# A change to a kernel

A Trainium2 kernel in Tile for eight cores. Each change is traced through the code before it is run; then its result is given, and at the end why.

## The inputs

From the reference program:

~~~python
D_MODEL = 2048
BATCH = 1
SEQ = 256
DEPTH = 1
CHUNK = 64
BLOCK_Q = 128
FOX_HEADS = 8
FOX_HEAD_DIM = 128
FOX_WIDTH = FOX_HEADS * FOX_HEAD_DIM
RET_HEADS = 8
RET_QK_DIM = 128
RET_V_DIM = 128
RET_QK_WIDTH = RET_HEADS * RET_QK_DIM
RET_V_WIDTH = RET_HEADS * RET_V_DIM
N_BRANCHES = 2
MEM_TOKENS = 256
MEM_HEADS = 4
MEM_HEAD_DIM = 128
MEM_WIDTH = MEM_HEADS * MEM_HEAD_DIM
PEER_HEADS = 8
PEER_NKEYS = 128
PEER_QUERY_DIM = 256
PEER_TOPK = 16
N_EXPERTS = PEER_NKEYS * PEER_NKEYS
PEER_TOKEN_BLOCK = 128
ROPE_BASE = 10000.0
EPS = 1e-6
IN_SPLIT_SIZES = (FOX_WIDTH, FOX_WIDTH, FOX_WIDTH, FOX_HEADS, RET_QK_WIDTH, RET_QK_WIDTH, RET_V_WIDTH, RET_V_WIDTH, N_BRANCHES * D_MODEL)
N_IN = sum(IN_SPLIT_SIZES)
kernel_name = 'hybrid_fox_retention_peer_block'
_drawn_inputs = setup_float32
def setup_float32(seed: int = 0) -> dict:
    key = jax.random.key(0)
    ks = jax.random.split(key, 24)
    f32 = jnp.float32
    L = DEPTH
    def nrm(k, shape, scale):
        return jax.random.normal(k, shape, f32) * scale
    def gain(k, n):
        return 1.0 + 0.02 * jax.random.normal(k, (L, n), f32)
    return {
        'x': nrm(ks[0], (BATCH, SEQ, D_MODEL), 1.0),
        'mem': nrm(ks[1], (BATCH, MEM_TOKENS, D_MODEL), 1.0),
        'ln_mix_g': gain(ks[2], D_MODEL),
        'w_in': nrm(ks[3], (L, D_MODEL, N_IN), D_MODEL ** -0.5),
        'b_forget': jax.random.uniform(ks[4], (L, FOX_HEADS), f32, 1.0, 6.0),
        'fox_q_norm_g': gain(ks[5], FOX_HEAD_DIM),
        'fox_k_norm_g': gain(ks[6], FOX_HEAD_DIM),
        'ret_norm_g': gain(ks[7], RET_V_WIDTH),
        'w_fox_up': nrm(ks[8], (L, FOX_WIDTH, D_MODEL), FOX_WIDTH ** -0.5),
        'w_ret_up': nrm(ks[9], (L, RET_V_WIDTH, D_MODEL), RET_V_WIDTH ** -0.5),
        'w_out': nrm(ks[10], (L, D_MODEL, D_MODEL), D_MODEL ** -0.5),
        'ln_mem_g': gain(ks[11], D_MODEL),
        'mem_norm_g': gain(ks[12], D_MODEL),
        'w_mq': nrm(ks[13], (L, D_MODEL, MEM_WIDTH), D_MODEL ** -0.5),
        'w_mkv': nrm(ks[14], (L, D_MODEL, 2 * MEM_WIDTH), D_MODEL ** -0.5),
        'mem_q_norm_g': gain(ks[15], MEM_HEAD_DIM),
        'mem_k_norm_g': gain(ks[16], MEM_HEAD_DIM),
        'w_mo': nrm(ks[17], (L, MEM_WIDTH, D_MODEL), MEM_WIDTH ** -0.5),
        'ln_ffn_g': gain(ks[18], D_MODEL),
        'w_peer_q': nrm(ks[19], (L, D_MODEL, PEER_HEADS * PEER_QUERY_DIM), D_MODEL ** -0.5),
        'peer_sub_keys': nrm(ks[20], (L, PEER_HEADS, 2, PEER_NKEYS, PEER_QUERY_DIM // 2), (PEER_QUERY_DIM // 2) ** -0.5),
        'peer_u': nrm(ks[21], (L, N_EXPERTS, D_MODEL), D_MODEL ** -0.5),
        'peer_v': nrm(ks[22], (L, N_EXPERTS, D_MODEL), 0.5),
    }
def setup_float32(seed=0):
    import zlib
    import numpy as np
    out = dict(_drawn_inputs(seed))
    spreads = {}
    factors = {'fox_q_norm_g': 3.803,
     'fox_k_norm_g': 4.058,
     'ret_norm_g': 2.78,
     'ln_mem_g': 5.513,
     'mem_norm_g': 4.335,
     'mem_q_norm_g': 5.488,
     'mem_k_norm_g': 4.537,
     'ln_ffn_g': 6.226}
    for name, (base, spread) in spreads.items():
        noise = np.random.default_rng([zlib.crc32(name.encode()), seed]).standard_normal(out[name].shape)
        drawn = base * np.exp(spread * noise) if base else spread * noise
        out[name] = jnp.asarray(drawn.astype(out[name].dtype))
    for name, factor in factors.items():
        out[name] = (out[name] * factor).astype(out[name].dtype)
    return out
def setup_inputs():
    return {k: jnp.asarray(v).astype(jnp.bfloat16) for k, v in setup_float32(0).items()}
~~~

## The kernel

This version passes the check below. Parts that the changes do not touch are left out, as marked.

~~~python
import math
import numpy as np
import concourse.bass as bass
from concourse import mybir
from concourse.masks import make_identity
BF = mybir.dt.bfloat16
F16 = mybir.dt.float16
F32 = mybir.dt.float32
U32 = mybir.dt.uint32
AF = mybir.ActivationFunctionType
OP = mybir.AluOpType
AX = mybir.AxisListType
ALL = ("core_a", "core_b", "hbm")
RG = [list(range(8))]
EPS = 1e-6
NEG = -1e30
def input_shard_spec():
    return {
        "w_fox_up": (None, None, ALL),
        "w_ret_up": (None, None, ALL),
        "w_out": (None, None, ALL),
        "w_mo": (None, None, ALL),
# ... lines 23 to 35 left out
def _tables():
# ... lines 37 to 54 left out
    for c in range(8):
        hs[c, :, c % 2] = 128.0 * EPS / 2048.0
    return cs.astype(np.float16), dec.astype(np.float16), sel, hs
def kernel(tc, ins, outs):
    nc = tc.nc
    V, S, G, T = nc.vector, nc.scalar, nc.gpsimd, nc.tensor
    pid = nc.partition_id()
    cs_np, dec_np, sel_np, hs_np = _tables()
    cs_d = nc.inline_tensor(cs_np, name="cs_tab")
# ... lines 64 to 66 left out
    ET = mybir.EngineType
# ... lines 68 to 74 left out
    ):
        def B(shape, dt=BF):
            return blk.tile(shape, dt, name="b", tag="b")
        def PS(shape, dt=F32):
            return pp.tile(shape, dt, name="p", tag="p")
        def O(shape, dt, name):
            return one.tile(shape, dt, name=name)
        def AG(shape, dt, name):
            return big.tile(shape, dt, name=name, tag="ag")
        def F2(shape, dt=F32):
            return rot.tile(shape, dt, name="f2", tag="f2", bufs=5)
        def F1(shape, dt=F32):
            return rot.tile(shape, dt, name="f1", tag="f1", bufs=10)
        def bc(ap, shape):
            return ap.to_broadcast(shape)
        class Exchange:
            def __init__(self, outs_, marks=None):
                self.marks, self.waited = marks, 0
                self.outs = [o if isinstance(o, bass.AP) else o[:] for o in outs_]
                self.cm = tc.collective(replica_groups=RG, shared_outs=self.outs, sems=len(outs_))
                self.cc = self.cm.__enter__()
                self.inc = []
            def send(self, src, **kw):
                j = len(self.inc)
                self.inc.append(self.cc.remote_dma_broadcast_einops(self.outs[j], src, remote_sem=self.cc.sems[j], **kw))
                if j + 1 in (self.marks or [len(self.outs)]):
                    while self.waited <= j:
                        w = self.waited
                        self.cc.wait_inc(self.cc.sems[w], self.inc[w], acquire=[self.outs[w]])
                        self.waited += 1
                if j + 1 == len(self.outs):
                    self.cm.__exit__(None, None, None)
        GATHER = dict(repeat="R p f -> S p R f")
        ROWS = dict(repeat="R p f -> S (R p) f")
# ... lines 109 to 111 left out
        def after_sends():
            gate_on[0] = G.memset(tick[:], 0.0)
        def load(dst, src):
            d = nc.sync.dma_start(dst, src)
            if gate_on[0] is not None:
                tc.add_manual_dep(d.ins, gate_on[0].ins.name, mybir.DependencyInfo(
                    mybir.DependencyClass.Sync, mybir.DependencyReason.DATA), reason="paced load")
                gate_on[0] = None
            return d
        HT = 128
# ... lines 122 to 136 left out
        o1 += [scr[:, x, h] for x in range(2) for h in range(2)]
        ex = Exchange(o1, marks=range(1, len(o1) + 1))
        S.preload_act_table_set("natural_log_exp_and_others")
        vt0 = O([16, 128], BF, "vt0")
        S.dma_start(vt0[:], ins["ln_mix_g"][0, :].rearrange("(k p) -> k p", p=128))
        NV = 11
# ... lines 143 to 149 left out
        bfg = O([128, 1], BF, "bfg")
        S.dma_start(bfg[:], bc(ins["b_forget"][0:1, 0:1], [128, 1]))
        xb = [B([128, 2048]) for _ in range(2)]
        for t in range(2):
            load(xb[t][:], ins["x"][0, 128 * t:128 * t + 128, :])
        w_in = ins["w_in"]
        def wrows(ap, halves=(0, 1)):
            ts_ = []
            for h in halves:
                t = B([128, 8, 256])
                load(t[:], ap(1024 * h).rearrange("(k p) n -> p k n", p=128))
                ts_.append(t)
            return ts_
        FF, GL = 3072, 7176
        off_a = pid * 896 + (pid // 4) * 8
        off_b = pid * 896 + ((pid + 5) // 8) * 8 + 384
        wA, wB = [], []
        for q in range(4):
            for ws, off, n in ((wA, off_a, 384), (wB, off_b, 512)):
                t = B([128, 4, n])
                load(t[:], w_in[0, 512 * q:512 * q + 512, bass.ds(off, n)].rearrange("(k p) n -> p k n", p=128))
                ws.append(t)
        def gate_half(br, h):
            t = B([128, 8, 256])
            load(t[:], w_in[0, 1024 * h:1024 * h + 1024, bass.ds(pid * 256 + GL + 2048 * br, 256)]
                 .rearrange("(k p) n -> p k n", p=128))
            return t
        w_g1 = [gate_half(1, 0)]
        w_ff = O([128, 16], BF, "w_ff")
        load(w_ff[:], w_in[0, :, bass.ds(pid + FF, 1)].rearrange("(k p) n -> p (k n)", p=128))
        w_g1.append(gate_half(1, 1))
        cst = F1([128, 2, 256], F16)
        load(cst[:], cs_d[:, :, :])
        dec = O([128, 384], F16, "dec")
        load(dec[:], dec_d[bass.ds(pid, 1), :, :].rearrange("o p f -> p (o f)"))
        def up_w(nm):
            t = B([128, 8, 256])
            load(t[:], ins[nm][0].rearrange("(k p) n -> p k n", p=128))
            return t
        idf = O([128, 128], F32, "idf")
        make_identity(nc, idf[:])
        idb = O([128, 128], BF, "idb")
        V.tensor_copy(idb[:], idf[:])
        idh = O([128, 128], F16, "idh")
        V.tensor_copy(idh[:], idf[:])
        ones = O([128, 128], BF, "ones")
        G.memset(ones[:], 1.0)
        epsc = O([128, 3], F32, "epsc")
        G.memset(epsc[:, 0:1], EPS)
        G.memset(epsc[:, 1:2], 128.0 * EPS * EPS)
        G.memset(epsc[:, 2:3], 0.0)
        tri = O([128, 256], BF, "tri")
        G.memset(tri[:], 1.0)
        G.affine_select(out=tri[:, 0:128], in_=tri[:, 0:128], compare_op=OP.is_ge, fill=0.0, base=0,
                        pattern=[[1, 128]], channel_multiplier=-1)
        negm = O([128, 128], BF, "negm")
        G.memset(negm[:], 0.0)
        G.affine_select(out=negm[:], in_=negm[:], compare_op=OP.is_ge, fill=NEG, base=0,
                        pattern=[[-1, 128]], channel_multiplier=1)
        swp = O([128, 128], F16, "swp")
        V.tensor_copy(swp[:, 0:64], idf[:, 64:128])
        V.tensor_copy(swp[:, 64:128], idf[:, 0:64])
        c8 = O([8, 128], F32, "c8")
        G.memset(c8[:], 1.0 / 2048.0)
        c8e = O([8, 1], F32, "c8e")
        G.memset(c8e[:], 128.0 * EPS / 2048.0)
        hsel = O([128, 128], F16, "hsel")
        G.memset(hsel[:], 0.0)
        for l in range(2):
            G.affine_select(out=hsel[:].rearrange("p (h a) -> p h a", a=16), in_=hsel[:].rearrange("p (h a) -> p h a", a=16),
                            compare_op=OP.not_equal, fill=1.0, base=-8 * l, pattern=[[-1, 8], [0, 16]], channel_multiplier=1)
        part = B([128, 8, 256], F16)
        G.memset(part[:], 0.0)
        iota = O([128, 128], F16, "iota")
        G.iota(iota[:], [[1, 128]], base=0, channel_multiplier=0, allow_small_or_imprecise_dtypes=True)
        p0 = PS([128, 16], BF)
        T.transpose(p0[:], vt0[:], idb[0:16, 0:16])
        g_mix = O([128, 16], F32, "g_mix")
        V.tensor_copy(g_mix[:], p0[:])
        def xp_unit(src, gain, res, t, h, kb=8):
            pt = PS([128, 8, 128], BF)
            for k in range(8):
                m = T.transpose(pt[:, k, :], src[t][:, 1024 * h + 128 * k:1024 * h + 128 * k + 128], idb[:])
            V.tensor_tensor(res[h][:, :, 128 * t:128 * t + 128], pt[:],
                            bc(gain[:, 8 * h:8 * h + 8].unsqueeze(2), [128, 8, 128]), OP.mult)
            return m
        def sumsq(src, nm):
            ssq = O([128, 2], F32, nm + "_ssq")
            for t in range(2):
                junk = B([128, 2048])
                S.activation(junk[:], src[t][:], AF.Square, accum_out=ssq[:, t:t + 1])
            return ssq
        def rowstats(ssq, nm):
            R = O([128, 2], F32, nm + "_R")
            V.tensor_scalar(R[:], ssq[:], 1.0 / 2048.0, EPS, OP.mult, OP.add)
            ln = O([128, 2], F32, nm + "_ln")
            S.activation(ln[:], R[:], AF.Ln)
            rs = O([128, 2], F32, nm + "_rs")
            S.activation(rs[:], ln[:], AF.Exp, scale=-0.5)
            pR = PS([128, 256])
            for t in range(2):
                T.matmul(pR[:, 128 * t:128 * t + 128], bc(R[:, t:t + 1], [128, 128]), idf[:], start=True, stop=True)
            eR = F1([128, 256])
            V.tensor_scalar(eR[:], pR[:], 128.0 * EPS, None, OP.mult)
            return rs, eR, pR
        def kx(a, k):
            return a[k // 8][:, k % 8, :]
        def projT(ps, w, act):
            for k in range(16):
                r = T.matmul(ps, w(k), kx(act, k), start=k == 0, stop=k == 15)
            return r
        def projN(ps, w, act, t):
            for k in range(16):
                T.matmul(ps, kx(act, k)[:, 128 * t:128 * t + 128], w(k), start=k == 0, stop=k == 15)
        def col(w):
            return lambda k: w[:, k, :]
        def rsqrt(dst, src, scale=1.0, bias=None):
            l = rot.tile(list(dst.shape), F32, name="rsl", tag="rsl%d" % math.prod(dst.shape[1:]),
                         bufs=1 if math.prod(dst.shape[1:]) > 256 else 2)
            S.activation(l[:], src, AF.Ln, scale=scale, bias=epsc[:, 2:3] if bias is None else bias)
            S.activation(dst, l[:], AF.Exp, scale=-0.5)
        xg = [B([128, 8, 256], F16) for _ in range(2)]
        for t in range(2):
            for h in range(2):
                xp_unit(xb, g_mix, xg, t, h)
        ssq = sumsq(xb, "x")
        p_w = [PS([128, 2, 256]) for _ in range(4)]
        def proj_quad(q):
            for j in range(7):
                for k in range(4):
                    w = wA[q][:, k, 128 * j:128 * j + 128] if j < 3 else wB[q][:, k, 128 * j - 384:128 * j - 256]
                    T.matmul(p_w[j // 2][:, j % 2, :], w, kx(xg, 4 * q + k), start=q + k + j % 2 == 0,
                             stop=q + k == 6 and (j % 2 == 1 or j == 6))
        proj_quad(0)
        proj_quad(1)
        pv = PS([128, NV], BF)
        T.transpose(pv[:], vt[:], idb[0:NV, 0:NV])
        rstd, eR, pR = rowstats(ssq, "x")
        lnb = F1([128, 256])
        S.activation(lnb[:], pR[:], AF.Ln)
        rstd_b = O([128, 256], F32, "rstd_b")
        S.activation(rstd_b[:], lnb[:], AF.Exp, scale=-0.5)
        vT = O([128, NV], F32, "vT")
        V.tensor_copy(vT[:], pv[:])
        V.tensor_scalar(vT[:, 1:2], vT[:, 1:2], math.sqrt(128.0), None, OP.mult)
        g_fq, g_fk, g_ret, g_mq, g_mk = (vT[:, j:j + 1] for j in range(5))
        g_memn, g_lm, g_ffn = vT[:, 5:7], vT[:, 7:9], vT[:, 9:11]
        proj_quad(2)
        proj_quad(3)
        for j in range(7):
            (S.copy if j // 2 % 2 else V.tensor_copy)(part[:, bass.ds((pid * 7 + j) % 8, 1), :], p_w[j // 2][:, j % 2:j % 2 + 1, :])
        ex.send(part[:], **A2A)
        after_sends()
        w_g0 = [gate_half(0, h) for h in range(2)]
        w_ru = up_w("w_ret_up")
        w_fu = up_w("w_fox_up")
        mo_ = F1([128, 2, 256], BF)
        load(mo_[:], ins["mem"][0].rearrange("(t p) n -> p t n", p=128))
        w_mk = F2([128, 2, 512], BF)
        load(w_mk[:], ins["w_mkv"][0, :, 0:512].rearrange("(k p) n -> p k n", p=128))
        w_mv = F2([128, 2, 512], BF)
        load(w_mv[:], ins["w_mkv"][0, :, 512:1024].rearrange("(k p) n -> p k n", p=128))
        def head(j):
            return rx[:, bass.ds((pid + j + 1) // 8 + j, 1), :].rearrange("p o t -> p (o t)")
        p_ff = PS([128, 2])
        for t in range(2):
            projN(p_ff[:, t:t + 1], lambda k: w_ff[:, k:k + 1], xg, t)
        zf = O([128, 2], F32, "zf")
        V.tensor_tensor(zf[:], p_ff[:], rstd[:], OP.mult)
        bff = O([128, 1], F32, "bff")
        V.tensor_copy(bff[:], bfg[:])
        V.tensor_scalar(zf[:], zf[:], bff[:, 0:1], None, OP.add)
        az = O([128, 2], F32, "az")
        S.activation(az[:], zf[:], AF.Abs)
        S.activation(az[:], az[:], AF.Exp, scale=-1.0)
        S.activation(az[:], az[:], AF.Ln, bias=1.0)
        nlf = O([128, 2], F32, "nlf")
        V.tensor_scalar(nlf[:], zf[:], -1.0, 0.0, OP.mult, OP.max)
        V.tensor_tensor(nlf[:], nlf[:], az[:], OP.add)
        nh = O([128, 2, 2], F16, "nh")
        V.tensor_copy(nh[:, 0, :], nlf[:])
        V.tensor_tensor(nh[:, 1, :], nlf[:], nh[:, 0, :], OP.subtract)
        rqk16 = O([128, 2, 256], F16, "rqk16")
        def rot_in(j):
            q16 = F1([128, 256], F16)
            V.tensor_tensor(q16[:], head(3 + j), rstd_b[:], OP.mult)
            return q16
        def rot_out(j, q16):
            p_rr = PS([128, 256])
            T.matmul(p_rr[:], swp[:], q16[:], start=True, stop=True)
            t1 = F1([128, 256])
            G.tensor_tensor(t1[:], q16[:], cst[:, 0, :], OP.mult)
            t2 = F1([128, 256])
            V.tensor_tensor(t2[:], p_rr[:], cst[:, 1, :], OP.mult)
            V.tensor_tensor(rqk16[:, j, :], t1[:], t2[:], OP.add)
        def softmax(p_s, out16, nm):
            mx = O([128, 1], F32, nm + "_mx")
            V.reduce_max(mx[:], p_s, axis=AX.X)
            V.tensor_scalar(mx[:], mx[:], -1.0, None, OP.mult)
            z = O([128, 1], F32, nm + "_z")
            S.activation(out16, p_s, AF.Exp, bias=mx[:, 0:1], accum_out=z[:])
            V.reciprocal(z[:], z[:])
            V.tensor_scalar(out16, out16, z[:, 0:1], None, OP.mult)
        P16 = O([128, 384], F16, "P16")
        def fox_logits(t):
            n = 128 * (t + 1)
            p_s = PS([128, n])
            T.matmul(p_s[:], qkn[:, 0, 128 * t:128 * t + 128], qkn[:, 1, 0:n], start=True, stop=False)
            for hl in range(2):
                for u in range(t + 1):
                    T.matmul(p_s[:, 128 * u:n], bc(nh[:, hl, u:u + 1], [128, 128]), tri[:, 0:n - 128 * u],
                             start=False, stop=False)
            T.matmul(p_s[:, 128 * t:n], idb[:], negm[:], start=False, stop=True)
            return p_s
        gt = [F2([128, 2, 256]) for _ in range(2)]
        p_g = {}
        def gate_mm(br, w, nt, h):
            if h == 0:
                p_g[br, nt] = PS([128, 256])
            for k in range(8):
                m = T.matmul(p_g[br, nt][:], w[h][:, k, 128 * nt:128 * nt + 128], xg[h][:, k, :],
                             start=h + k == 0, stop=h + k == 8)
            if h == 1:
                V.tensor_tensor(gt[br][:, nt, :], p_g[br, nt][:], rstd_b[:], OP.mult)
            return m
        for nt in range(2):
            gate_mm(1, w_g1, nt, 0)
        sqk = F1([128, 2, 256], BF)
        for j in range(2):
            S.activation(sqk[:, j, :], head(j), AF.Square)
        q16 = [rot_in(j) for j in range(2)]
        gate_mm(1, w_g1, 0, 1)
        p_ss = PS([128, 2, 256])
        T.matmul(p_ss[:], ones[:], sqk[:], start=True, stop=True)
        ssk = F2([128, 2, 256])
        V.tensor_tensor(ssk[:], p_ss[:], bc(eR[:].unsqueeze(1), [128, 2, 256]), OP.add)
        rqk = F2([128, 2, 256])
        rsqrt(rqk[:], ssk[:])
        zg = F1([128, 256])
        G.tensor_tensor(zg[:], head(6), rstd_b[:], OP.mult)
        for j in range(2):
            rot_out(j, q16[j])
        p_rv = PS([128, 2, 128], F16)
        p_fv = PS([128, 2, 128], F16)
        for t in range(2):
            T.transpose(p_rv[:, t, :], head(5)[:, 128 * t:128 * t + 128], idh[:])
        for t in range(2):
            T.transpose(p_fv[:, t, :], head(2)[:, 128 * t:128 * t + 128], idh[:])
        rvm = O([128, 2], F32, "rvm")
        rv16 = O([128, 2, 128], F16, "rv16")
        V.reduce_sum(rvm[:], p_rv[:], axis=AX.X)
        V.tensor_scalar(rvm[:], rvm[:], 1.0 / 128.0, None, OP.mult)
        for t in range(2):
            V.tensor_scalar(rv16[:, t, :], p_rv[:, t, :], rvm[:, t:t + 1], rstd[:, t:t + 1], OP.subtract, OP.mult)
        gate_mm(1, w_g1, 1, 1)
        qkn = O([128, 2, 256], F16, "qkn")
        V.scalar_tensor_tensor(qkn[:, 0, :], head(0), g_fq, rqk[:, 0, :], OP.mult, OP.mult)
        V.scalar_tensor_tensor(qkn[:, 1, :], head(1), g_fk, rqk[:, 1, :], OP.mult, OP.mult)
        p_a = PS([128, 384])
        T.matmul(p_a[:, 0:256], rqk16[:, 1, 0:128], rqk16[:, 0, :], start=True, stop=True)
        T.matmul(p_a[:, 256:384], rqk16[:, 1, 128:256], rqk16[:, 0, 128:256], start=True, stop=True)
        att = O([128, 384], F16, "att")
        V.tensor_tensor(att[:], p_a[:], dec[:], OP.mult)
        gate_mm(0, w_g0, 0, 0)
        p_s0, p_s1 = fox_logits(0), fox_logits(1)
        p_y = PS([128, 256])
        T.matmul(p_y[:], rv16[:, 0, :], att[:, 0:256], start=True, stop=False)
        T.matmul(p_y[:, 128:256], rv16[:, 1, :], att[:, 256:384], start=False, stop=True)
        fv16 = O([128, 2, 128], F16, "fv16")
        for t in range(2):
            S.activation(fv16[:, t, :], p_fv[:, t, :], AF.Copy, scale=rstd[:, t:t + 1])
        ysq = F1([128, 256], BF)
        S.activation(ysq[:], p_y[:], AF.Square)
        gate_mm(0, w_g0, 1, 0)
        p_v = PS([128, 256])
        T.matmul(p_v[:], ones[:], ysq[:], start=True, stop=True)
        softmax(p_s0[:], P16[:, 0:128], "fox0")
        yr = F1([128, 256])
        rsqrt(yr[:], p_v[:], scale=1.0 / 128.0, bias=epsc[:, 0:1])
        zc = F1([128, 256])
        G.tensor_scalar(zc[:], zg[:], -80.0, None, OP.max)
        S.activation(zc[:], zc[:], AF.Exp, scale=-1.0)
        S.activation(zc[:], zc[:], AF.Ln, bias=1.0)
        S.activation(zc[:], zc[:], AF.Exp, scale=-1.0)
        softmax(p_s1[:], P16[:, 128:384], "fox1")
        sg = F1([128, 256])
        V.scalar_tensor_tensor(sg[:], zg[:], g_ret, zc[:], OP.mult, OP.mult)
        o_ret = O([128, 256], F16, "o_ret")
        V.tensor_tensor(yr[:], yr[:], sg[:], OP.mult)
        V.tensor_tensor(o_ret[:], p_y[:], yr[:], OP.mult)
        ex.send(o_ret[:], **GATHER)
        gate_mm(0, w_g0, 0, 1)
        p_pt = PS([128, 384], F16)
        for u in range(3):
            T.transpose(p_pt[:, 128 * u:128 * u + 128], P16[:, 128 * u:128 * u + 128], idh[:])
        PT = O([128, 384], F16, "PT")
        V.tensor_copy(PT[:], p_pt[:])
        p_o = PS([128, 256])
        T.matmul(p_o[:], fv16[:, 0, :], PT[:, 0:256], start=True, stop=False)
        T.matmul(p_o[:, 128:256], fv16[:, 1, :], PT[:, 256:384], start=False, stop=True)
        o_fox = O([128, 256], F16, "o_fox")
        S.copy(o_fox[:], p_o[:])
        ex.send(o_fox[:], **GATHER)
        S.activation(gt[1][:], gt[1][:], AF.Sigmoid)
        after_sends()
        xo = F1([128, 2, 256], BF)
        load(xo[:], ins["x"][0, :, bass.ds(pid * 256, 256)].rearrange("(t p) n -> p t n", p=128))
        hs = O([8, 2], F32, "hs")
        load(hs[:], hs_d[bass.ds(pid, 1), :, :].rearrange("o p f -> p (o f)"))
        def out_ap(r):
            return ins["w_out"][0, r:r + 1024, :]
        w_out = wrows(out_ap)
        w_mq = B([128, 2, 512])
        load(w_mq[:], ins["w_mq"][0].rearrange("(k p) n -> p k n", p=128))
        w_mo = B([128, 4, 256])
        load(w_mo[:], ins["w_mo"][0].rearrange("(r p) n -> p r n", p=128))
        gate_mm(0, w_g0, 1, 1)
        for nt in range(2):
            S.activation(gt[0][:, nt, :], gt[0][:, nt, :], AF.Sigmoid)
        S.preload_act_table_set("natural_log_exp_and_others")
        def colsums(sq, n):
            p_q = PS([128, n])
            for nt in range(2):
                T.matmul(p_q[:], ones[:], sq[nt], start=nt == 0, stop=nt == 1)
            row_ = F1([1, n])
            S.copy(row_[:], p_q[0:1, :])
            return row_
        p_m = PS([128, 2, 256], BF)
# ... lines 478 to 481 left out
        for nt in range(2):
            V.tensor_scalar(mgo[:, nt, :], p_m[:, nt, :], g_memn[:, nt:nt + 1], None, OP.mult)
        msq = F1([128, 2, 256], BF)
        S.activation(msq[:], p_m[:], AF.Square)
        kp = B([128, 4, 2, 256], F16)
        vp = B([128, 4, 2, 2, 128], F16)
        for h in range(4):
# ... lines 489 to 491 left out
            for d in range(2):
                (S.copy if h % 2 else V.tensor_copy)(kp[:, h, d, :], p_k[:])
            if h == 1:
                row_m = colsums([msq[:, nt, :] for nt in range(2)], 256)
        ex.send(row_m[:], **ROWS)
        ex.send(kp[:].rearrange("p h d f -> p (h d) f"), **A2A)
        for t in range(2):
            p_v = PS([128, 512])
            for nt in range(2):
                T.matmul(p_v[:], mgo[:, nt, 128 * t:128 * t + 128], w_mv[:, nt, :], start=nt == 0, stop=nt == 1)
            for d in range(2):
                (S.copy if t else V.tensor_copy)(vp[:, :, d, t, :], p_v[:].rearrange("p (h e) -> p h e", h=4))
        ex.send(vp[:].rearrange("p h d t e -> p (h d) (t e)"), **A2A)
        m_r = F2([128, 2, 256])
        for nt in range(2):
            p_u = PS([128, 256])
# ... lines 508 to 511 left out
        for x in range(2):
            ts_ = slice(HT * x, HT * x + HT)
            p_u = PS([128, 2, HT])
            for nt in range(2):
                for k in range(8):
                    T.matmul(p_u[:, nt, :], w_fu[:, k, 128 * nt:128 * nt + 128], oall[1][:, k, ts_],
                             start=nt + k == 0, stop=nt + k == 8)
            m_f = F1([128, 2, HT])
            V.tensor_tensor(m_f[:], p_u[:], gt[0][:, :, ts_], OP.mult)
            V.tensor_tensor(m16[x][:], m_f[:], m_r[:, :, ts_], OP.add)
            ex.send(m16[x][:].rearrange("p j t -> p (j t)"), **GATHER)
        def wmm(p, w, a, half, start=False, nts=(0, 1)):
            for nt in nts:
                for r in range(4 * half, 4 * half + 4):
                    for j in range(2):
                        T.matmul(p[:, nt, :], w[half][:, (2 * r + j) % 8, 128 * nt:128 * nt + 128], a(r, j),
                                 start=start and nt + j + r == 0, stop=half == 1 and nt + j == 2 and r == 7)
        def share(p, gain):
            g16 = F1([128, 2, HT], F16)
            V.tensor_tensor(g16[:], p, bc(gain.unsqueeze(2), [128, 2, HT]), OP.mult)
            sq = F1([128, 2, HT], BF)
            S.activation(sq[:], p, AF.Square)
            return g16, sq
        def q_part(x):
            qp = F1([128, 4, HT], F16)
            for g in range(2):
                p_qp = PS([128, 2, HT])
                for h in range(2):
                    for nt in range(2):
                        c0 = 256 * g + 128 * h
                        T.matmul(p_qp[:, h, :], w_mq[:, nt, c0:c0 + 128], a1[x][0][:, nt, :],
                                 start=h + nt == 0, stop=h + nt == 2)
                (S.copy if g else V.tensor_copy)(qp[:, 2 * g:2 * g + 2, :], p_qp[:])
            ex.send(qp[:].rearrange("p h (b t) -> p (h b) t", b=2), **A2A)
        def q_row(x):
            ex.send(colsums([a1[x][1][:, nt, :] for nt in range(2)], HT)[:], **ROWS)
        def ma(x):
            return lambda r, j: mall[x][:, r, j, :]
        def pq_ap(r):
            return ins["w_peer_q"][0, r:r + 1024, :]
        x1o = F2([128, 2, 2, HT])
        p_x = [PS([128, 2, HT]) for _ in range(2)]
        for x in range(2):
            for nt in range(2):
                T.matmul(p_x[x][:, nt, :], xo[:, x, 128 * nt:128 * nt + 128], idb[:], start=nt == 0, stop=False)
        us, UT = {}, {}
        NPE = 3
        def u_load(il):
            us[il] = B([128, 2048])
            load(us[il][:], ins["peer_u"][0, 128 * il:128 * il + 128, :])
        u_units = [(il, hf) for il in range(NPE) for hf in range(2)]
        u_ps = []
        def fill_mm():
            il, hf = u_units.pop(0)
            if hf == 0:
                UT[il] = B([128, 16, 128])
            p_ut = PS([128, 8, 128], BF)
            for k in range(8):
                T.transpose(p_ut[:, k, :], us[il][:, 1024 * hf + 128 * k:1024 * hf + 128 * k + 128], idb[:])
            u_ps.append((UT[il][:, 8 * hf:8 * hf + 8, :], p_ut))
        def fill_ev(eng):
            d_, p_ = u_ps.pop(0)
            eng(d_, p_[:])
        def fill(n, act=False):
            for _ in range(n):
                fill_mm()
                fill_ev(S.copy if act else V.tensor_copy)
        p_s, p_sq, rq, mx, PM, z, sqs = {}, {}, {}, {}, {}, {}, {}
        def q_in(x):
            p_q = PS([128, 64])
            for r in range(8):
                T.matmul(p_q[:], idh[:], qr[x][:, r, :], start=r == 0, stop=r == 7)
            mq16 = O([128, 64], F16, "mq16_%d" % x)
            V.tensor_copy(mq16[:], p_q[:])
            sq = F1([128, 64], BF)
            S.activation(sq[:], p_q[:], AF.Square)
            p_sq = PS([64, 1])
            for b in range(2):
                T.matmul(p_sq[:], s8a[x][:, 64 * b:64 * b + 64], hs[:, b:b + 1], start=b == 0, stop=False)
            return mq16, sq, p_sq
        wmm(p_x[0], w_out, ma(0), 0)
# ... lines 593 to 607 left out
        rstd_m = O([128, 2], F32, "rstd_m")
        rsqrt(rstd_m[:], p_rm[:], bias=epsc[:, 0:1])
        p_mk = PS([128, 256])
        for r in range(8):
            T.matmul(p_mk[:], idh[:], kr[:, r, :], start=r == 0, stop=r == 7)
        sk = F1([128, 256], BF)
        S.activation(sk[:], p_mk[:], AF.Square)
        p_sk = PS([128, 256])
        T.matmul(p_sk[:], bc(c8e[:], [8, 128]), s8m[:], start=True, stop=False)
        wmm(p_x[1], w_out, ma(1), 1, nts=(0,))
        T.matmul(p_sk[:], ones[:], sk[:], start=False, stop=True)
        wmm(p_x[1], w_out, ma(1), 1, nts=(1,))
        gmm = O([128, 1], F32, "gmm")
        V.tensor_scalar(gmm[:], g_mk, g_mq, math.sqrt(128.0), OP.mult, OP.mult)
        rk = F1([128, 256])
        rsqrt(rk[:], p_sk[:], bias=epsc[:, 1:2])
        a1.append(share(p_x[1][:], g_lm))
        qa = q_in(0)
# ... lines 626 to 631 left out
        VT = []
        def v_load(n):
            for _ in range(n):
                vtile = B([128, 2048])
                il = len(VT)
                load(vtile[:], ins["peer_v"][0, 128 * il:128 * il + 128, :])
                VT.append(vtile)
        def logits(x, mq16, sq, p_sq):
            p_s[x] = PS([64, 256])
            T.matmul(p_s[x][:], mq16[:], mk16[:], start=True, stop=True)
            T.matmul(p_sq[:], sq[:], ones[:, 0:1], start=False, stop=True)
            rq[x] = O([64, 1], F32, "rq%d" % x)
            rsqrt(rq[x][:], p_sq[:], bias=epsc[0:64, 1:2])
        def exps_of(x):
            PM[x] = O([64, 256], F16, "PM%d" % x)
            z[x] = O([64, 1], F32, "mem_z%d" % x)
            S.activation(PM[x][:], p_s[x][:], AF.Exp, bias=mx[x][:, 0:1], scale=rq[x][:, 0:1], accum_out=z[x][:])
        def probs(x):
            V.reciprocal(z[x][:], z[x][:])
            V.tensor_scalar(PM[x][:], PM[x][:], z[x][:, 0:1], None, OP.mult)
            p_pm = PS([128, 2, 64], F16)
            for m in range(2):
                T.transpose(p_pm[:, m, :], PM[x][:, 128 * m:128 * m + 128], idh[0:64, 0:64])
            return p_pm
        def probs_t(x, p_pm):
            PMT = O([128, 2, 64], F16, "PMT%d" % x)
            V.tensor_copy(PMT[:], p_pm[:])
            return PMT
        def attend(x, PMT):
            p_om = PS([128, 64])
            for m in range(2):
                T.matmul(p_om[:], mv16[:, m, :], PMT[:, m, :], start=m == 0, stop=m == 1)
            om16 = O([128, 64], F16, "om16_%d" % x)
            V.tensor_copy(om16[:], p_om[:])
            ex.send(om16[:], **GATHER)
        def row_max(x):
            mx[x] = O([64, 1], F32, "mem_mx%d" % x)
            V.reduce_max(mx[x][:], p_s[x][:], axis=AX.X)
        def row_scale(x):
            V.scalar_tensor_tensor(mx[x][:], mx[x][:], -1.0, rq[x][:], OP.mult, OP.mult)
# ... lines 672 to 675 left out
        for t in range(2):
            for r in range(8):
                T.matmul(p_mv[t][:], idh[:], vr[:, r, 128 * t:128 * t + 128], start=r == 0, stop=r == 7)
        exps_of(0)
        p_pm = probs(0)
        mv16 = O([128, 2, 128], F16, "mv16")
        V.tensor_scalar(mv16[:, 0, :], p_mv[0][:], rstd_m[:, 0:1], None, OP.mult)
        S.activation(mv16[:, 1, :], p_mv[1][:], AF.Copy, scale=rstd_m[:, 1:2])
        PMT = probs_t(0, p_pm)
        qb = q_in(1)
# ... lines 686 to 693 left out
        fill_mm()
        x1g = F2([128, 2, 2, HT])
        for x in range(2):
            S.copy(x1o[:, x], p_x[x][:])
            G.tensor_tensor(x1g[:, x], x1o[:, x], bc(g_ffn.unsqueeze(2), [128, 2, HT]), OP.mult)
        fill_ev(S.copy)
        fill_ev(S.copy)
        p_pm = probs(1)
        PMT = probs_t(1, p_pm)
        x2o = O([128, 2, 2, HT], F32, "x2o")
        sq2 = [F1([128, 2, HT], BF) for _ in range(2)]
        def mem_out(x):
            p_x2 = PS([128, 2, HT])
            for nt in range(2):
                for h in range(4):
                    T.matmul(p_x2[:, nt, :], w_mo[:, h, 128 * nt:128 * nt + 128],
                             omall[x][:, 2 * h:2 * h + 2, :].rearrange("p b t -> p (b t)"),
                             start=nt + h == 0, stop=nt + h == 4)
            return p_x2
        def x2_share(x, p_x2):
            g16 = F1([128, 2, HT], F16)
            for nt in range(2):
                V.scalar_tensor_tensor(g16[:, nt, :], p_x2[:, nt, :], g_ffn[:, nt:nt + 1], x1g[:, x, nt, :],
                                       OP.mult, OP.add)
            ex.send(g16[:].rearrange("p j t -> p (j t)"), **GATHER)
            V.tensor_tensor(x2o[:, x], p_x2[:], x1o[:, x], OP.add)
            S.activation(sq2[x][:], x2o[:, x], AF.Square)
        p_xa = mem_out(0)
# ... lines 722 to 726 left out
        keysT = O([128, 2, 128], BF, "keysT")
        S.copy(keysT[:], p_kt[:])
        fill_mm()
        fill_mm()
        fill_ev(V.tensor_copy)
        fill_ev(S.copy)
        x2_share(1, mem_out(1))
        fill_mm()
        fill_mm()
        fill_ev(V.tensor_copy)
        for x in range(2):
            ex.send(colsums([sq2[x][:, nt, :] for nt in range(2)], HT)[:], **ROWS)
        after_sends()
        v_load(2)
        fill_ev(S.copy)
        st = {}
        for x in range(2):
# ... lines 744 to 746 left out
        def peer_scores(x, between=None):
            p_pq = PS([128, 2, HT])
            wmm(p_pq, w_pq, lambda r, j: x2all[:, x, r, j, :], 0, True)
            p_r2 = PS([128, HT])
            T.matmul(p_r2[:], c8[:], s8b[x][:], start=True, stop=True)
            rsqrt(r2b[:, x], p_r2[:], bias=epsc[:, 0:1])
            if between:
                between()
            wmm(p_pq, w_pq, lambda r, j: x2all[:, x, r, j, :], 1)
            pq16 = O([128, 2, HT], F16, "pq16_%d" % x)
            V.tensor_tensor(pq16[:], p_pq[:], bc(r2b[:, x].unsqueeze(1), [128, 2, HT]), OP.mult)
            return pq16
        def score_out(x, pq16):
            scs = F1([128, 2, HT])
            for hf in range(2):
                p_sc = PS([128, HT])
                T.matmul(p_sc[:], keysT[:, hf, :], pq16[:, hf, :], start=True, stop=True)
                (S.copy if hf else V.tensor_copy)(scs[:, hf, :], p_sc[:])
            for hf in range(2):
                ex.send(scs[:, hf, :].rearrange("p (s t) -> p s t", s=8), **A2A)
        gel = O([128, 16, 256], F16, "gel")
        p_e, u_next, e_next = {}, [0], [0]
        def u_mm(rs=range(8)):
            il = u_next[0]
            if rs[0] == 0:
                p_e[il] = PS([128, 2, HT])
            u_next[0] += rs[-1] == 7
            for r in rs:
                for j in range(2):
                    T.matmul(p_e[il][:], UT[il][:, 2 * r + j, :], x2all[:, :, r, j, :], start=j + r == 0, stop=j + r == 8)
        def u_ev():
            il = e_next[0]
            e_next[0] += 1
            e_, r_ = p_e[il][:].rearrange("p x t -> p (x t)"), r2b[:].rearrange("p x t -> p (x t)")
            if il < 13:
                S.copy(gel[:, il, :], e_)
                G.tensor_tensor(gel[:, il, :], gel[:, il, :], r_, OP.mult)
            else:
                V.tensor_tensor(gel[:, il, :], e_, r_, OP.mult)
# ... lines 786 to 790 left out
        def u_xbar(n):
            for _ in range(n):
                il = NPE + x_next[0]
                x_next[0] += 1
                UT[il] = B([128, 16, 128])
                nc.sync.dma_start_transpose(UT[il][:], ins["peer_u"][0, 128 * il:128 * il + 128, :])
# ... lines 797 to 802 left out
        s2d = nc.dram_tensor("s2d", [2, 8, 16, 2, 128], F16)
        q3, ix16 = {}, {}
        def topk_t(x):
            p_t = PS([128, 2, 128])
            for h in (1, 0):
                T.transpose(p_t[:, h, :], scr[:, x, h].rearrange("p r t -> p (r t)"), idf[:])
            return p_t
        def topk_in(x, p_t):
            s2 = rot.tile([128, 2, 128], F16, name="s2", tag="s2")
# ... lines 812 to 824 left out
        def topk_mid(x, tops):
# ... lines 826 to 837 left out
            wc = rot.tile([128, 112], F32, name="wc", tag="wc")
# ... lines 839 to 850 left out
        def topk_end(x, eng, p_t, tops, wks, fin, t1c, dl, nm2, zz):
# ... lines 852 to 863 left out
            L = rot.tile([128, 3, 8, 16], F32, name="L", tag="L")
# ... lines 865 to 867 left out
        def topk_tr(L):
            p_x3 = PS([128, 3, 16])
            for q in range(3):
                u_mm(range(q, q + 1))
                T.matmul(p_x3[:, q, :], L[:, q].rearrange("p h a -> p (h a)"), sel[:, 8:24], start=q == 0, stop=q == 2)
            return p_x3
        def topk_out(x, p_x3):
            q3[x] = O([128, 3, 16], F32, "q3_%d" % x)
            V.tensor_copy(q3[x][:], p_x3[:])
            ix16[x] = O([128, 16], F16, "ix16_%d" % x)
            V.tensor_copy(ix16[x][:], q3[x][:, 2, :])
# ... lines 879 to 881 left out
        def g_tr(q):
            p_b[q] = PS([128, 4, 128])
            T.matmul(p_b[q][:].rearrange("p u k -> p (u k)"), hsel[:],
                     st[q // 4][:, 4 * (q % 4):4 * (q % 4) + 4, :].rearrange("p u k -> p (u k)"), start=True, stop=True)
        def g_eq(q):
            x, t = q // 4, 4 * (q % 4)
            Ab[q] = rot.tile([128, 4, 128], F16, name="Ab", tag="Ab")
            V.tensor_tensor(Ab[q][:], bc(iota[:].unsqueeze(1), [128, 4, 128]),
                            bc(ix16[x][:, t:t + 4].unsqueeze(2), [128, 4, 128]), OP.is_equal)
        def g_exp(q):
            x, t = q // 4, 4 * (q % 4)
            Eb[q] = rot.tile([128, 4, 128], F16, name="Eb", tag="Eb")
            for u in range(4):
                S.activation(Eb[q][:, u, :], p_b[q][:, u, :], AF.Exp, bias=q3[x][:, 1, t + u:t + u + 1])
        def g_mask(q):
            x, t = q // 4, 4 * (q % 4)
            Bb[q] = rot.tile([128, 4, 128], F16, name="Bb", tag="Bb")
            for u in range(4):
                V.scalar_tensor_tensor(Bb[q][:, u, :], p_b[q][:, u, :], q3[x][:, 0, t + u:t + u + 1], Eb[q][:, u, :],
                                       OP.is_ge, OP.mult)
        def g_out(q):
            p_gm = PS([128, 4, 128])
            for u in range(4):
                T.matmul(p_gm[:, u, :], Bb[q][:, u, :], Ab[q][:, u, :], start=True, stop=True)
            o = gs[q // 4][:, :, :, 4 * (q % 4):4 * (q % 4) + 4].rearrange("p c i t -> p t c i")
            i_ = p_gm[:].rearrange("p t (c i) -> p t c i", c=8)
            S.copy(o, i_)
# ... lines 909 to 982 left out
        W = gel
        def gelu(a, b):
            S.activation(gel[:, a:b, :], gel[:, a:b, :], AF.Gelu_apprx_tanh)
        def w_mul(h, a, b):
            for il in range(a, b):
                wv = gel[:, il, HT * h:HT * h + HT].rearrange("p (r t) -> p r t", t=16)
                V.tensor_tensor(wv, gr[h][:, :, il, :], wv, OP.mult)
# ... lines 990 to 998 left out
        def v_rows(p, nt, r, t0, n, start, stop):
            c0 = 256 * r + 128 * nt
            for il in range(16):
                T.matmul(p, VT[il][:, c0:c0 + 128], W[:, il, t0:t0 + n], start=start and il == 0, stop=stop and il == 15)
        def v_send(part, n):
            rp = B([128, 8, 2, n], F16)
            Exchange([rp[:].rearrange("p r j t -> p r (j t)")]).send(part[:].rearrange("p r j t -> p r (j t)"), **A2A)
            red = F1([128, 2, n])
            V.reduce_sum(red[:], rp[:].rearrange("p r j t -> p j t r"), axis=AX.X)
            return red
        def v_out(red, t0, n, fo=None):
# ... lines 1010 to 1014 left out
            ft = rot.tile([n, 256], BF, name="ft", tag="ft%d" % n)
# ... lines 1016 to 1022 left out
        part = B([128, 8, 2, 128], F16)
        p_w = [PS([128, 4, 128]) for _ in range(4)]
# ... lines 1025 to 1031 left out
        part = B([128, 8, 2, 64], F16)
# ... lines 1033 to 1046 left out
        part = B([128, 2, 8, 64], F16)
        ft = O([64, 2, 128], BF, "ft_last")
        def last_sum(nt):
            p_f = PS([64, 128])
            T.matmul(p_f[:], x2o[:, 1, nt, 64:128], idf[:], start=True, stop=False)
            for r in range(8):
                T.matmul(p_f[:], rp[:, nt, r, :], idh[:], start=False, stop=r == 7)
            V.tensor_copy(ft[:, nt, :], p_f[:])
            el.send(ft[:, nt, :], **GATHER)
        for nt in range(2):
# ... lines 1057 to 1069 left out
~~~

## The check

Each version is built for the chip and then run in the instruction-level simulator with its race detector on. The run must end, and the outputs must be finite and agree with the reference within bounds. A version can fail by a data race, a semaphore race, a deadlock, NaN or inf, wrong values, a read of memory that it has not written, or a refusal by the build. The simulator fills memory that was never written with NaN and refuses most reads of bytes that still belong to an earlier tile. Tile gives a tile its slot at its first write; tiles of one tag take their slots in the order in which the code first writes them, while other ready work may be reordered; a deadlock over slots is found when the kernel is built.

## Change 1, to the kernel above

~~~diff
--- before.py
+++ after.py
@@ -182,6 +182,7 @@
         load(cst[:], cs_d[:, :, :])
         dec = O([128, 384], F16, "dec")
         load(dec[:], dec_d[bass.ds(pid, 1), :, :].rearrange("o p f -> p (o f)"))
+        w_g0 = [gate_half(0, h) for h in range(2)]
         def up_w(nm):
             t = B([128, 8, 256])
             load(t[:], ins[nm][0].rearrange("(k p) n -> p k n", p=128))
@@ -192,6 +193,8 @@
         V.tensor_copy(idb[:], idf[:])
         idh = O([128, 128], F16, "idh")
         V.tensor_copy(idh[:], idf[:])
+        cen = O([128, 128], F16, "cen")
+        V.tensor_scalar(cen[:], idf[:], -1.0 / 128.0, None, OP.add)
         ones = O([128, 128], BF, "ones")
         G.memset(ones[:], 1.0)
         epsc = O([128, 3], F32, "epsc")
@@ -250,8 +253,11 @@
             for t in range(2):
                 T.matmul(pR[:, 128 * t:128 * t + 128], bc(R[:, t:t + 1], [128, 128]), idf[:], start=True, stop=True)
             eR = F1([128, 256])
-            V.tensor_scalar(eR[:], pR[:], 128.0 * EPS, None, OP.mult)
-            return rs, eR, pR
+            V.tensor_scalar(eR[:], pR[:], EPS, None, OP.mult)
+            e2 = F1([128, 2, 256], BF)
+            V.tensor_copy(e2[:, 0, :], eR[:])
+            V.tensor_tensor(e2[:, 1, :], eR[:], e2[:, 0, :], OP.subtract)
+            return rs, e2, pR
         def kx(a, k):
             return a[k // 8][:, k % 8, :]
         def projT(ps, w, act):
@@ -269,8 +275,8 @@
             S.activation(l[:], src, AF.Ln, scale=scale, bias=epsc[:, 2:3] if bias is None else bias)
             S.activation(dst, l[:], AF.Exp, scale=-0.5)
         xg = [B([128, 8, 256], F16) for _ in range(2)]
-        for t in range(2):
-            for h in range(2):
+        for h in range(2):
+            for t in range(2):
                 xp_unit(xb, g_mix, xg, t, h)
         ssq = sumsq(xb, "x")
         p_w = [PS([128, 2, 256]) for _ in range(4)]
@@ -284,7 +290,7 @@
         proj_quad(1)
         pv = PS([128, NV], BF)
         T.transpose(pv[:], vt[:], idb[0:NV, 0:NV])
-        rstd, eR, pR = rowstats(ssq, "x")
+        rstd, e2, pR = rowstats(ssq, "x")
         lnb = F1([128, 256])
         S.activation(lnb[:], pR[:], AF.Ln)
         rstd_b = O([128, 256], F32, "rstd_b")
@@ -297,10 +303,9 @@
         proj_quad(2)
         proj_quad(3)
         for j in range(7):
-            (S.copy if j // 2 % 2 else V.tensor_copy)(part[:, bass.ds((pid * 7 + j) % 8, 1), :], p_w[j // 2][:, j % 2:j % 2 + 1, :])
+            V.tensor_copy(part[:, bass.ds((pid * 7 + j) % 8, 1), :], p_w[j // 2][:, j % 2:j % 2 + 1, :])
         ex.send(part[:], **A2A)
         after_sends()
-        w_g0 = [gate_half(0, h) for h in range(2)]
         w_ru = up_w("w_ret_up")
         w_fu = up_w("w_fox_up")
         mo_ = F1([128, 2, 256], BF)
@@ -330,18 +335,6 @@
         V.tensor_copy(nh[:, 0, :], nlf[:])
         V.tensor_tensor(nh[:, 1, :], nlf[:], nh[:, 0, :], OP.subtract)
         rqk16 = O([128, 2, 256], F16, "rqk16")
-        def rot_in(j):
-            q16 = F1([128, 256], F16)
-            V.tensor_tensor(q16[:], head(3 + j), rstd_b[:], OP.mult)
-            return q16
-        def rot_out(j, q16):
-            p_rr = PS([128, 256])
-            T.matmul(p_rr[:], swp[:], q16[:], start=True, stop=True)
-            t1 = F1([128, 256])
-            G.tensor_tensor(t1[:], q16[:], cst[:, 0, :], OP.mult)
-            t2 = F1([128, 256])
-            V.tensor_tensor(t2[:], p_rr[:], cst[:, 1, :], OP.mult)
-            V.tensor_tensor(rqk16[:, j, :], t1[:], t2[:], OP.add)
         def softmax(p_s, out16, nm):
             mx = O([128, 1], F32, nm + "_mx")
             V.reduce_max(mx[:], p_s, axis=AX.X)
@@ -372,73 +365,69 @@
             if h == 1:
                 V.tensor_tensor(gt[br][:, nt, :], p_g[br, nt][:], rstd_b[:], OP.mult)
             return m
-        for nt in range(2):
-            gate_mm(1, w_g1, nt, 0)
+        G.tensor_tensor(cst[:], cst[:], bc(rstd_b[:].unsqueeze(1), [128, 2, 256]), OP.mult)
+        p_ss = PS([128, 2, 256])
+        for hl in range(2):
+            T.matmul(p_ss[:], ones[:], bc(e2[:, hl, :].unsqueeze(1), [128, 2, 256]), start=hl == 0, stop=False)
+        gate_mm(1, w_g1, 0, 0)
+        gate_mm(1, w_g1, 0, 1)
+        gate_mm(1, w_g1, 1, 0)
         sqk = F1([128, 2, 256], BF)
+        p_rr = PS([128, 2, 256])
+        p_vv = PS([128, 4, 128])
+        t1 = F2([128, 2, 256])
         for j in range(2):
             S.activation(sqk[:, j, :], head(j), AF.Square)
-        q16 = [rot_in(j) for j in range(2)]
-        gate_mm(1, w_g1, 0, 1)
-        p_ss = PS([128, 2, 256])
-        T.matmul(p_ss[:], ones[:], sqk[:], start=True, stop=True)
-        ssk = F2([128, 2, 256])
-        V.tensor_tensor(ssk[:], p_ss[:], bc(eR[:].unsqueeze(1), [128, 2, 256]), OP.add)
+            T.matmul(p_rr[:, j, :], swp[:], head(3 + j), start=True, stop=True)
+            G.tensor_tensor(t1[:, j, :], head(3 + j), cst[:, 0, :], OP.mult)
+        for j in range(2):
+            T.matmul(p_ss[:, j, :], ones[:], sqk[:, j, :], start=False, stop=j == 1)
+        for t in range(2):
+            T.matmul(p_vv[:, t, :], head(5)[:, 128 * t:128 * t + 128], cen[:], start=True, stop=True)
+        for t in range(2):
+            T.matmul(p_vv[:, 2 + t, :], head(2)[:, 128 * t:128 * t + 128], idh[:], start=True, stop=True)
         rqk = F2([128, 2, 256])
-        rsqrt(rqk[:], ssk[:])
+        rsqrt(rqk[:], p_ss[:])
         zg = F1([128, 256])
         G.tensor_tensor(zg[:], head(6), rstd_b[:], OP.mult)
-        for j in range(2):
-            rot_out(j, q16[j])
-        p_rv = PS([128, 2, 128], F16)
-        p_fv = PS([128, 2, 128], F16)
-        for t in range(2):
-            T.transpose(p_rv[:, t, :], head(5)[:, 128 * t:128 * t + 128], idh[:])
-        for t in range(2):
-            T.transpose(p_fv[:, t, :], head(2)[:, 128 * t:128 * t + 128], idh[:])
-        rvm = O([128, 2], F32, "rvm")
+        V.tensor_tensor(p_rr[:], p_rr[:], bc(cst[:, 1, :].unsqueeze(1), [128, 2, 256]), OP.mult)
+        V.tensor_tensor(rqk16[:], t1[:], p_rr[:], OP.add)
+        gate_mm(1, w_g1, 1, 1)
+        p_a = PS([128, 384])
+        T.matmul(p_a[:, 0:256], rqk16[:, 1, 0:128], rqk16[:, 0, :], start=True, stop=True)
+        T.matmul(p_a[:, 256:384], rqk16[:, 1, 128:256], rqk16[:, 0, 128:256], start=True, stop=True)
         rv16 = O([128, 2, 128], F16, "rv16")
-        V.reduce_sum(rvm[:], p_rv[:], axis=AX.X)
-        V.tensor_scalar(rvm[:], rvm[:], 1.0 / 128.0, None, OP.mult)
-        for t in range(2):
-            V.tensor_scalar(rv16[:, t, :], p_rv[:, t, :], rvm[:, t:t + 1], rstd[:, t:t + 1], OP.subtract, OP.mult)
-        gate_mm(1, w_g1, 1, 1)
+        fv16 = O([128, 2, 128], F16, "fv16")
+        for d_, o in ((rv16, 0), (fv16, 2)):
+            for t in range(2):
+                S.activation(d_[:, t, :], p_vv[:, o + t, :], AF.Copy, scale=rstd[:, t:t + 1])
         qkn = O([128, 2, 256], F16, "qkn")
         V.scalar_tensor_tensor(qkn[:, 0, :], head(0), g_fq, rqk[:, 0, :], OP.mult, OP.mult)
         V.scalar_tensor_tensor(qkn[:, 1, :], head(1), g_fk, rqk[:, 1, :], OP.mult, OP.mult)
-        p_a = PS([128, 384])
-        T.matmul(p_a[:, 0:256], rqk16[:, 1, 0:128], rqk16[:, 0, :], start=True, stop=True)
-        T.matmul(p_a[:, 256:384], rqk16[:, 1, 128:256], rqk16[:, 0, 128:256], start=True, stop=True)
         att = O([128, 384], F16, "att")
         V.tensor_tensor(att[:], p_a[:], dec[:], OP.mult)
+        zc = F1([128, 256])
+        G.tensor_scalar(zc[:], zg[:], -80.0, None, OP.max)
+        S.activation(zc[:], zc[:], AF.Exp, scale=-1.0)
+        S.activation(zc[:], zc[:], AF.Ln, bias=1.0)
+        S.activation(zc[:], zc[:], AF.Exp, scale=-1.0)
         gate_mm(0, w_g0, 0, 0)
         p_s0, p_s1 = fox_logits(0), fox_logits(1)
         p_y = PS([128, 256])
         T.matmul(p_y[:], rv16[:, 0, :], att[:, 0:256], start=True, stop=False)
         T.matmul(p_y[:, 128:256], rv16[:, 1, :], att[:, 256:384], start=False, stop=True)
-        fv16 = O([128, 2, 128], F16, "fv16")
-        for t in range(2):
-            S.activation(fv16[:, t, :], p_fv[:, t, :], AF.Copy, scale=rstd[:, t:t + 1])
         ysq = F1([128, 256], BF)
         S.activation(ysq[:], p_y[:], AF.Square)
-        gate_mm(0, w_g0, 1, 0)
+        softmax(p_s0[:], P16[:, 0:128], "fox0")
+        softmax(p_s1[:], P16[:, 128:384], "fox1")
+        gate_mm(0, w_g0, 0, 1)
         p_v = PS([128, 256])
         T.matmul(p_v[:], ones[:], ysq[:], start=True, stop=True)
-        softmax(p_s0[:], P16[:, 0:128], "fox0")
         yr = F1([128, 256])
         rsqrt(yr[:], p_v[:], scale=1.0 / 128.0, bias=epsc[:, 0:1])
-        zc = F1([128, 256])
-        G.tensor_scalar(zc[:], zg[:], -80.0, None, OP.max)
-        S.activation(zc[:], zc[:], AF.Exp, scale=-1.0)
-        S.activation(zc[:], zc[:], AF.Ln, bias=1.0)
-        S.activation(zc[:], zc[:], AF.Exp, scale=-1.0)
-        softmax(p_s1[:], P16[:, 128:384], "fox1")
         sg = F1([128, 256])
         V.scalar_tensor_tensor(sg[:], zg[:], g_ret, zc[:], OP.mult, OP.mult)
-        o_ret = O([128, 256], F16, "o_ret")
-        V.tensor_tensor(yr[:], yr[:], sg[:], OP.mult)
-        V.tensor_tensor(o_ret[:], p_y[:], yr[:], OP.mult)
-        ex.send(o_ret[:], **GATHER)
-        gate_mm(0, w_g0, 0, 1)
+        gate_mm(0, w_g0, 1, 0)
         p_pt = PS([128, 384], F16)
         for u in range(3):
             T.transpose(p_pt[:, 128 * u:128 * u + 128], P16[:, 128 * u:128 * u + 128], idh[:])
@@ -447,6 +436,10 @@
         p_o = PS([128, 256])
         T.matmul(p_o[:], fv16[:, 0, :], PT[:, 0:256], start=True, stop=False)
         T.matmul(p_o[:, 128:256], fv16[:, 1, :], PT[:, 256:384], start=False, stop=True)
+        o_ret = O([128, 256], F16, "o_ret")
+        V.tensor_tensor(yr[:], yr[:], sg[:], OP.mult)
+        V.tensor_tensor(o_ret[:], p_y[:], yr[:], OP.mult)
+        ex.send(o_ret[:], **GATHER)
         o_fox = O([128, 256], F16, "o_fox")
         S.copy(o_fox[:], p_o[:])
         ex.send(o_fox[:], **GATHER)
~~~

### Trace

1. Hunks in order.
 - `w_g0` loads move up: tag `b`, sync queue, pacing gate.
 - `cen`: new [128,128] F16 constant, 256 B per partition.
 - `rowstats`: `eR` loses the factor 128; a BF16 pair `e2` (tag `f1`) is returned in its place.
 - `xp_unit` loop order becomes h outer.
 - `part` evacuation goes wholly to the Vector engine; the old `w_g0` line goes.
 - `rot_in` and `rot_out` go.
 - Main hunk: `cst` is scaled in place by `rstd_b`; `p_ss` is seeded by `e2`; `p_rr` and `p_vv` are packed banks; `t1` becomes tag `f2`; `ssk`, `rvm`, `p_rv`, `p_fv` go; `zc`, softmax, gate and `o_ret` lines are reordered.
 - `o_ret` send moves to just before the `o_fox` send.

2. Tag `b`: can moving `w_g0` earlier starve `part` or `xg`? First writes in printed order are now `xb` 2, `wA`/`wB` 8, `w_g1` 2, `w_g0` 2, `part` 1, `xg` 2: 17 tiles, then two `junk`. The slot count is in a left-out line, but a lower bound is printed. `v_rows` reads `VT[il]` for all 16 `il`, and each `VT` tile comes from `B([128, 2048])`. `v_send` needs `part` and `rp` at the same time, with later `v_rows` still to read `VT`. So at least 18 slots exist in a version that builds. The 17 tiles plus `junk` 0 fit with nothing freed. `junk` 1 can take `junk` 0's slot, since nothing reads `junk`. `proj_quad(0)` also frees `wA[0]` and `wB[0]` without needing `junk`. Whether the left-out lines between 122 and 149 take `b` tiles is unseen; even so, the `proj_quad(0)` releases depend only on tiles ahead of `junk`. No cycle appears in what is printed.

3. Pacing gate: `after_sends()` sets `gate_on[0]`, and the next `load` consumes it. That was `gate_half(0, 0)`; it is now `up_w("w_ret_up")`. The gate is a memset of `tick`, issued after the send, and depends on no load of `w_ru`. The earlier `w_g0` loads have nothing pending from it. `gate_mm(0, w_g0, ...)` still follows the loads by data dependence.

4. Is `cen` the centring matrix? `V.tensor_scalar(cen[:], idf[:], -1.0 / 128.0, None, OP.add)` gives I − 1/128. Both −1/128 and 127/128 are exact in F16. `T.matmul(p_vv[:, t, :], head(5)[...], cen[:])` computes lhsT.T @ rhs: out[token, e] = head[e, token] − (1/128)·Σ_f head[f, token]. The old code subtracted `rvm`, the mean over e of the transposed tile, which is the same number; `rstd` on token partitions now comes from the ScalarE scale. The `fv` half with `idh` is the transpose, now in fp32. `rv16` equals the old value up to rounding.

5. Is epsilon preserved? `pR` holds R[n] on every partition m, because `bc(R[:, t:t + 1])` is the stationary operand and `idf` the moving one. `eR` is EPS·R[n] on each of 128 partitions. `ones` sums 128 of them: 128·EPS·R, the old `eR`. `e2[:, 1]` carries the BF16 residual, so `p_ss` receives nearly the fp32 value. The broadcast of `e2[:, hl, :]` over two halves gives 512 output columns, one bank.

6. Accumulation flags in `p_ss`: hl = 0 has start over all 512 columns, hl = 1 accumulates. Then j = 0 writes columns 0–255 and j = 1 columns 256–511, both with `start=False`. No other start enters that bank, since each `PS` tile has a bank to itself. The Trainium skill's PSUM page says a matmul without the first flag adds where the bit is set, and hl = 0 set every bit. The last one, j = 1, carries stop. `rsqrt(rqk[:], p_ss[:])` then reads a full sum on ScalarE, which may read PSUM.

7. `p_rr`: j = 0 and j = 1 each have start and stop. The second start clears the bits of the bank, not the data (same page), and j = 0 is already complete. `p_vv` has four such closed groups, 4·128·4 = 2048 bytes. Neither loses a sum.

8. Rotation: old result was (head·rstd)·cos + swap(head·rstd)·sin. `rstd_b` varies only along tokens, and `swp` permutes partitions, so scaling both `cst` planes by `rstd_b` commutes. `G.tensor_tensor(cst[:], cst[:], ...)` is elementwise in place with all operands in SBUF; it precedes every read of `cst`. The Pool reads of `cst[:, 0, :]` follow it, and Tile supplies the wait. The F16 rounding of the scaled table is about 2^-11, comparable with the dropped rounding of `q16`.

9. Legality: `V.tensor_tensor(p_rr[:], p_rr[:], bc(cst[:, 1, :]...))` has one PSUM input and a 4-byte PSUM output. The next line reads `t1` from SBUF and `p_rr`. Again one PSUM input. The `G.tensor_tensor` and `G.tensor_scalar` calls of this hunk touch only `cst`, `rstd_b`, `head`, `t1`, `zg`, `zc`, all SBUF. Matmul dtype pairs: `ones`/`e2`/`sqk` BF16; `swp`/`head`, `head`/`cen`, `head`/`idh` F16, given that `head(5)` was already transposed with `idh` into F16. No low-precision reduction is added.

10. Reads of `rx`: the new PE reads come after `ex.send(part[:], **A2A)`, whose marks make `wait_inc` with `acquire` run at that send. Old `T.transpose` already read `head` on PE behind the same acquire. The early `p_ss` seed and `gate_mm(1, ...)` read only local data.

11. PSUM slots of tag `p`: first writes run `p_ss`, `p_g[1,0]`, `p_g[1,1]`, `p_rr`, `p_vv`, `p_a`, `p_g[0,0]`, `p_s0`, `p_s1`, `p_y`, `p_v`, `p_g[0,1]`, `p_pt`, `p_o`. `p_g[1,0]` is drained before `p_g[1,1]` opens. At `p_vv` the tiles with accesses still to be written are `p_ss`, `p_g[1,1]`, `p_rr`, `p_vv`: four. At `p_y`: `p_g[0,0]`, `p_s0`, `p_s1`, `p_y`: four. At `p_o`: `p_y`, `p_g[0,1]`, `p_o`, since `p_pt` was copied to `PT`. The earlier `p_w` quartet with `pv` and `pR` already needs six, so none of these exceeds what exists.

12. Tag `f2`, five slots: `w_mk`, `w_mv`, `gt[1]`, `t1`, `rqk`, then `gt[0]`. `t1` ends at `rqk16`, before `gate_mm(0, w_g0, 0, 1)` writes `gt[0]`. `t1` takes the place of `ssk`.
 Tag `f1`, ten slots: `cst`, `eR`, `e2`, `lnb`, `mo_`, `sqk`, `zg`, `zc`, `ysq`, `yr`, then `sg` eleventh. `eR`, `lnb`, `e2`, `sqk` and `cst` have all had their last use by then. The slot size stays within existing 1 KiB tiles.

13. Names and sends: `zc` is written before `sg`; `fv16`, `qkn`, `rv16` before `fox_logits` and `p_y`. `yr` is made before `o_ret`. `ex.send(o_ret)` still precedes `ex.send(o_fox)`, so index `len(self.inc)` maps to the same output and semaphore on all cores. Nothing between the old and new place of the send reads the gathered `o_ret`. The `xp_unit` loop writes the same four disjoint blocks of `xg`, and `part` keeps the same slots with one engine.

14. Weighing: no value, bank, slot or wait fault was found. The riskiest new access is the four-matmul accumulation in `p_ss`, closed by `start=hl == 0` over the whole bank and `start=False` afterwards. What stays open is the left-out pool sizes; step 2 bounds only the slots of tag `b`. The forecast is a pass.

Verdict before the run: it passes the check (chance of passing: 88 in 100).

### Result

The version passed the check.

## Why change 1 passed

A near version deadlocked:

~~~text
concourse.bass_interp.DeadlockException: Deadlock detected!
Tile f2_547 (needed by I-548, InstTensorTensor from kernel.py::394) is waiting for a slot of tag 'f2' (without tag= or offset=, a tile's tag is its name) of pool 'rot' (bufs=5); all of that tag's slots are held by f2_438, f2_440, f2_493, f2_528, f2_541.
If the tiles on a line above must be live at the same time, raise bufs= for their tag or give some of them another tag.
Core 0, ins I-549, InstTensorTensor from kernel.py::395 deadlocked waiting for instruction I-548, InstTensorTensor from kernel.py::394 to complete in instruction I-549
[cut]
~~~

From that version to this one:

~~~diff
--- before.py
+++ after.py
@@ -391,7 +391,6 @@
         zg = F1([128, 256])
         G.tensor_tensor(zg[:], head(6), rstd_b[:], OP.mult)
-        t2 = F2([128, 2, 256])
-        V.tensor_tensor(t2[:], p_rr[:], bc(cst[:, 1, :].unsqueeze(1), [128, 2, 256]), OP.mult)
-        V.tensor_tensor(rqk16[:], t1[:], t2[:], OP.add)
+        V.tensor_tensor(p_rr[:], p_rr[:], bc(cst[:, 1, :].unsqueeze(1), [128, 2, 256]), OP.mult)
+        V.tensor_tensor(rqk16[:], t1[:], p_rr[:], OP.add)
         gate_mm(1, w_g1, 1, 1)
         p_a = PS([128, 384])
~~~

The tightest place is tag `f2`, five slots. In printed order the first writes are `w_mk`, `w_mv`, `gt[1]`, `t1`, `rqk`. `w_mv` is read only later, in the memory projection, and `gt[1]` by its Sigmoid, which stands above that projection but also below the rotation; the reads of `w_mk` are in left-out lines. `rqk` is last read by the two `qkn` lines, which stand below the rotation, and `t1` by the write of `rqk16`. So the tag is full while the rotation forms its product.

The change moved `t1` from tag `f1` (in the removed `rot_out`) to `f2`, in the place that `ssk` had. The passing lines take no sixth tile: `V.tensor_tensor(p_rr[:], p_rr[:], ...)` puts the product back into its own PSUM bank, with one PSUM input and fp32 output, and the next line adds `t1`.

The near version wrote `t2 = F2([128, 2, 256])` there. Its message shows `f2_547`, needed by I-548, waiting while `f2_438`, `f2_440`, `f2_493`, `f2_528`, `f2_541` hold all five slots. These are likely the five tiles above, in that order. I-549, the add that last reads `t1`, waits for I-548: the release of `t1` lies behind `t2` itself. The `qkn` lines, which would release `rqk`, read nothing of `t2` but stand below it; the message does not say why they did not go first. The message gives the slot rule. Tile found this at build, so no chip program existed.

The trace in hindsight. The forecast was right. Step 12 decided it: it lists the five `f2` tiles, with `gt[0]` sixth, and says `t1` "takes the place of `ssk`". Recounting the 17 tiles of tag `b`, the ten of `f1`, and the PSUM counts of four, four, three and six agrees with the printed code. Step 14 called the `p_ss` accumulation riskiest; the near run shows `f2` slots were the tighter place. Step 2's bound of 18 partly rests on left-out lines, since the `v_send` calls are not printed. Step 10's link from `rx` to the first send also rests on left-out lines. The pass settles the slot doubts, at build, and, in the simulator, the `p_ss` flags and the in-place `p_rr` write.

To carry over. When a change moves a temporary into a tag of fixed slots, list that tag's tiles in first-write order and check that a slot is released by work that does not depend on the newest tile, by data or by a fixed order on its engine. Here one extra `f2` tile, `t2`, was the difference between deadlock and pass.
